# A change to a kernel

A Trainium2 kernel in Tile. Each change is traced through the code before it is run; then its result is given, and at the end why.

## The inputs

From the reference program:

~~~python
D_MODEL = 1024
BATCH = 1
SEQ = 2048
DEPTH = 1
GRID_W = 64
CTX_LEN = 256
N_MIXERS = 4
N_MOD = 6
EPS = 1e-6
FFN_HIDDEN = -(-8 * D_MODEL // (3 * 256)) * 256
GLA_HEADS = 4
GLA_QK = D_MODEL // 2
GLA_VD = D_MODEL
GLA_DK = GLA_QK // GLA_HEADS
GLA_DV = GLA_VD // GLA_HEADS
GLA_RANK = 16
GLA_GATE_NORM = 16.0
GLA_CHUNK = 64
GLA_IN = 2 * GLA_QK + GLA_VD + D_MODEL + 2 * GLA_RANK
HY_SHORT = 3
HY_BANDS = 16
HY_EMB = 1 + 2 * HY_BANDS
HY_FILTER_DIM = 64
HY_DECAY_TARGET = 1e-2
HY_FAST_DECAY = 0.3
HY_SLOW_DECAY = 1.5
ML_HEADS = 4
ML_INNER = 2 * D_MODEL
ML_DH = ML_INNER // ML_HEADS
ML_BLOCK = 4
ML_NBLOCKS = ML_INNER // ML_BLOCK
ML_CONV = 3
ML_CHUNK = 64
S5_GROUP = 16
S5_GROUPS = D_MODEL // S5_GROUP
S5_STATE = 64
S5_DT_MIN = 1e-3
S5_DT_MAX = 1e-1
N_GLA = (DEPTH + 3) // N_MIXERS
N_HY = (DEPTH + 2) // N_MIXERS
N_ML = (DEPTH + 1) // N_MIXERS
N_S5 = DEPTH // N_MIXERS
kernel_name = 'hybrid_gla_hyena_mlstm_s5_trunk'
~~~

The reference program's inputs, by name, type and shape:

~~~text
x: float32 [1, 2048, 1024]
c: float32 [1, 1024]
ctx: float32 [1, 256, 1024]
c_ctx: float32 [1024]
mod_w: float32 [1, 1024, 6144]
mod_b: float32 [1, 6144]
norm_g: float32 [1, 4, 1024]
ffn_w_in: float32 [1, 1024, 5632]
ffn_w_out: float32 [1, 2816, 1024]
gla_w_in: float32 [1, 1024, 3104]
gla_w_gate: float32 [1, 2, 16, 512]
gla_b_gate: float32 [1, 2, 512]
gla_norm_g: float32 [1, 256]
gla_w_out: float32 [1, 1024, 1024]
hy_w_in: float32 [0, 1024, 3072]
hy_conv_w: float32 [0, 3, 3072]
hy_conv_b: float32 [0, 3072]
hy_f_w1: float32 [0, 33, 64]
hy_f_b1: float32 [0, 64]
hy_f_w2: float32 [0, 64, 64]
hy_f_b2: float32 [0, 64]
hy_f_w3: float32 [0, 64, 2048]
hy_f_freq: float32 [0, 64]
hy_f_bias: float32 [0, 1024]
hy_w_out: float32 [0, 1024, 1024]
ml_w_in: float32 [0, 1024, 4096]
ml_conv_w: float32 [0, 3, 2048]
ml_conv_b: float32 [0, 2048]
ml_w_q: float32 [0, 512, 4, 4]
ml_w_k: float32 [0, 512, 4, 4]
ml_w_v: float32 [0, 512, 4, 4]
ml_w_gates: float32 [0, 2, 6144, 8]
ml_b_gates: float32 [0, 2, 8]
ml_norm_g: float32 [0, 2048]
ml_skip: float32 [0, 2048]
ml_w_out: float32 [0, 2048, 1024]
s5_lam_re: float32 [0, 2, 64, 64]
s5_lam_im: float32 [0, 2, 64, 64]
s5_log_dt: float32 [0, 2, 64]
s5_b_re: float32 [0, 64, 64, 16]
s5_b_im: float32 [0, 64, 64, 16]
s5_c_re: float32 [0, 64, 16, 64]
s5_c_im: float32 [0, 64, 16, 64]
s5_d: float32 [0, 1024]
s5_w_glu: float32 [0, 1024, 2048]
~~~

## The kernel

This version passes the check below. Parts that the changes do not touch are left out, as marked.

~~~python
from contextlib import ExitStack
import concourse.bass as bass
from concourse import mybir
from concourse.masks import make_identity
from concourse._compat import with_exitstack
F32 = mybir.dt.float32
F32R = mybir.dt.float32r
I32 = mybir.dt.int32
AF = mybir.ActivationFunctionType
ALU = mybir.AluOpType
PSUM = bass.MemoryType.PSUM
DRAM = bass.MemoryType.DRAM
D = 1024
S = 2048
SC = 256
F = 2816
H = 4
DK = 128
DV = 256
EPS = 1e-6
KT = D // 128
GT = 512
NG = S // GT
NC_ = S // 128
FT = F // 128
F_PARTS = ((0, 8), (8, 15), (15, 22))
@with_exitstack
def trunk(ctx, tc, x, cx, modw, cols, rows, consts, wqkr, wv, wglr, wgate, wout, w1, w2, out):
    nc = tc.nc
    sync = nc.sync
    st = nc.sync
    cst = ctx.enter_context(tc.tile_pool(name="cst", bufs=1))
    dram = ctx.enter_context(tc.tile_pool(name="dram", bufs=1, space=DRAM))
    q_d = [dram.tile([H, 128, GT], F32, name=f"q_d{g}") for g in range(NG)]
    k_d = [dram.tile([H, 128, GT], F32, name=f"k_d{g}") for g in range(NG + 1)]
    v_d = [dram.tile([4, 128, D], F32, name=f"v_d{g}") for g in range(NG + 1)]
    r_d = [dram.tile([KT, 128, GT], F32, name=f"r_d{g}") for g in range(NG)]
    h2_d = [dram.tile([KT, 128, GT], F32, name=f"h2_d{g}") for g in range(NG)]
    l1_d = [dram.tile([128, D], F32, name=f"l1_d{c}") for c in range(NC_)]
    op_d = [dram.tile([128, D], F32, name=f"op_d{c}") for c in range(NC_)]
    ub_d = [dram.tile([128, D], F32, name=f"ub_d{c}") for c in range(NC_)]
    qb_d = [dram.tile([128, H, 128], F32, name=f"qb_d{c}") for c in range(NC_)]
    ident = cst.tile([128, 128], F32, name="ident")
    make_identity(nc, ident)
    col = cst.tile([128, 100], F32, name="col")
    sync.dma_start(out=col, in_=cols)
    ones = cst.tile([128, 128], F32, name="ones")
    nc.gpsimd.memset(ones, 1.0)
    nhalf = cst.tile([128, 4], F32, name="nhalf")
    nc.gpsimd.memset(nhalf, -0.5)
    mcol = cst.tile([128, 3, 3, KT], F32, name="mcol")
    A_d = [dram.tile([1, D], F32, name=f"A_d{j}") for j in range(2)]
    lnDb = cst.tile([128, NC_ + 2, H, 2], F32, name="lnDb")
    fb = cst.tile([128, NC_, H], F32, name="fb")
    Tb = cst.tile([128, H, DV], F32, name="Tb")
    def split(src, hi, lo, e_hi="act"):
        if e_hi == "act":
            nc.scalar.copy(out=hi, in_=src)
        else:
            nc.vector.tensor_copy(out=hi, in_=src)
        nc.vector.tensor_sub(out=lo, in0=src, in1=hi.bitcast(F32))
    def rstd_of(pool, ss, n, width, tag):
        m = pool.tile([128, n], F32, name="m" + tag, tag="m" + tag, bufs=3)
        nc.gpsimd.tensor_scalar(out=m, in0=ss, scalar1=1.0 / width, scalar2=EPS, op0=ALU.mult, op1=ALU.add)
        rs = pool.tile([128, n], F32, name="r" + tag, tag="r" + tag, bufs=3)
        nc.gpsimd.tensor_tensor(out=rs, in0=m, in1=nhalf[:, 0:n], op=ALU.pow)
        return rs
    def mm3(ps, ahi, alo, bhi, blo, start, stop):
        nc.tensor.matmul(out=ps, lhsT=ahi, rhs=bhi, start=start, stop=False)
        nc.tensor.matmul(out=ps, lhsT=ahi, rhs=blo, start=False, stop=False)
        nc.tensor.matmul(out=ps, lhsT=alo, rhs=bhi, start=False, stop=stop)
    def norm_tile(pool, src, rtag):
        junk = pool.tile([128, D], F32, name="xh", tag="xh", bufs=4)
        ss = pool.tile([128, 1], F32, name="ss", tag="ss", bufs=3)
        nc.scalar.activation(out=junk, in_=src, func=AF.Square, accum_out=ss)
        rs = rstd_of(pool, ss, 1, float(D), rtag)
        nc.vector.tensor_scalar_mul(out=junk, in0=src, scalar1=rs[:, 0:1])
        return junk
    def transp_mod(psp, ptag, nb, xhs, k, dst, sc, sh):
        n = len(xhs)
        tp = psp.tile([128, 512], F32, name="tp", tag=ptag, bufs=nb)
        for t in range(n):
            nc.tensor.transpose(out=tp[:, 128 * t:128 * t + 128], in_=xhs[t][:, 128 * k:128 * k + 128], identity=ident)
        nc.scalar.activation(out=dst, in_=tp[:, 0:128 * n], func=AF.Identity, scale=sc, bias=sh)
    p1 = ExitStack()
    p1t = ExitStack()
    hk = p1t.enter_context(tc.tile_pool(name="hk", bufs=2, side="right"))
    wp = p1t.enter_context(tc.tile_pool(name="wp", bufs=2, side="right"))
    c1 = p1.enter_context(tc.tile_pool(name="c1", bufs=1))
    hp = p1.enter_context(tc.tile_pool(name="hp", bufs=2))
    def norm_rows(src, nt):
        xhs = []
        for t in range(nt):
            xt = hp.tile([128, D], F32, name="xt", tag="xt", bufs=2)
            sync.dma_start(out=xt, in_=src[128 * t:128 * t + 128, :])
            xhs.append(norm_tile(hp, xt, "a"))
        return xhs
    silu = cst.tile([128, 2, KT], F32, name="silu")
# ... lines 99 to 105 left out
    with tc.tile_pool(name="pro", bufs=1) as pro, tc.tile_pool(name="prop", bufs=1, space=PSUM) as prop:
        pm = [prop.tile([128, 512], F32, name=f"pm{n}") for n in range(3)]
        macc = [pro.tile([128, 512], F32, name=f"macc{a}") for a in range(2)]
        for k in range(KT):
            mw = pro.tile([128, 2048], F32, name="mw", tag="mw", bufs=4)
# ... lines 111 to 121 left out
            if k == 4:
                xh_ctx = norm_rows(cx, SC // 128)
        mrow = pro.tile([2, 1536], F32, name="mrow")
        for n in range(3):
            nc.scalar.copy(out=mrow[:, 512 * n:512 * n + 512], in_=pm[n][0:2, :])
        pmc = prop.tile([128, 16, 2], F32, name="pmc")
        pmd = prop.tile([128, 2, 4, 2], F32, name="pmd")
        for n in range(12):
            nc.tensor.transpose(out=pmc[:, n, :], in_=mrow[:, 128 * n:128 * n + 128], identity=ident[0:2, 0:2])
        for a in range(2):
            for n in range(4):
                nc.tensor.matmul(out=pmd[:, a, n, :], lhsT=macc[a][:, 128 * n:128 * n + 128], rhs=ones[:, 0:2], start=True, stop=True)
        for a in range(2):
            nc.vector.tensor_add(out=mcol[:, a, 0, :], in0=pmc[:, 0:8, a], in1=col[:, 16:24])
# ... lines 136 to 139 left out
    gp = p1.enter_context(tc.tile_pool(name="gp", bufs=1, reuse_waits="tile"))
    ps1 = p1t.enter_context(tc.tile_pool(name="ps1", bufs=1, space=PSUM, reuse_waits="tile"))
    psg = p1.enter_context(tc.tile_pool(name="psg", bufs=1, space=PSUM, reuse_waits="tile", side="right"))
    mask = [c1.tile([128, 128], I32, name=f"mask{z}") for z in range(2)]
    Mz = [c1.tile([128, 130], F32R, name=f"Mz{z}") for z in range(2)]
    Tf = gp.tile([128, H, DV], F32, name="Tf")
    wgl_hi = c1.tile([128, KT, 128], F32R, name="wgl_hi")
    wgl_lo = c1.tile([128, KT, 128], F32R, name="wgl_lo")
    glrS = [c1.tile([128, GT], F32R, name=f"glrS{i}") for i in range(2)]
    wg = [c1.tile([128, 512], F32R, name=f"wg{z}") for z in range(2)]
    def load_consts():
        ctf = hp.tile([128, D], F32, name="ctf", tag="xt", bufs=2)
        sync.dma_start(out=ctf[:, 0:516], in_=consts)
        for z in range(2):
            nc.vector.tensor_copy(out=mask[z], in_=ctf[:, 128 * z:128 * z + 128])
            nc.vector.tensor_copy(out=Mz[z], in_=ctf[:, 256 + 130 * z:256 + 130 * z + 130])
        lo = wgl_lo.rearrange("p k m -> p (k m)")
        t0 = hp.tile([128, D], F32, name="t0", tag="xt", bufs=2)
        sync.dma_start(out=t0, in_=wglr)
        split(t0, wgl_hi.rearrange("p k m -> p (k m)"), lo)
        for i in range(2):
            nc.vector.tensor_copy(out=glrS[i].rearrange("p (a b) -> p a b", b=128),
                                  in_=ones.unsqueeze(1).to_broadcast([128, 4, 128]))
        for z in range(2):
            t1 = hp.tile([128, D], F32, name="t1", tag="xt", bufs=2)
            sync.dma_start(out=t1[:, 0:512], in_=wgate[z])
            nc.vector.tensor_copy(out=wg[z], in_=t1[:, 0:512])
            nc.vector.tensor_sub(out=t1[:, 0:512], in0=t1[:, 0:512], in1=wg[z].bitcast(F32))
            nc.vector.tensor_scalar_mul(out=t1[:, 0:512], in0=t1[:, 0:512], scalar1=col[:, 99:100])
            nc.vector.scalar_tensor_tensor(out=wg[z], in0=wg[z].bitcast(F32), scalar=col[:, 98:99], in1=t1[:, 0:512],
                                           op0=ALU.mult, op1=ALU.add)
    def make_h(xhs, nt, a):
        hi = [hk.tile([128, GT], F32R, name="hhi", tag="hhi", bufs=10) for k in range(KT)]
        lo = [hk.tile([128, GT], F32R, name="hlo", tag="hlo", bufs=10) for k in range(KT)]
        n = 128 * nt
        for k in range(KT):
            hf = hp.tile([128, GT], F32, name="hf", tag="hf", bufs=2)
            transp_mod(ps1, "tp", 2, xhs, k, hf[:, 0:n], mcol[:, a, 1, k:k + 1], mcol[:, a, 0, k:k + 1])
            split(hf[:, 0:n], hi[k][:, 0:n], lo[k][:, 0:n], "dve")
        return hi, lo
    def load_w(src, tag, wpool, width=1024):
        nb = 5 if tag else 3
        w = wpool.tile([128, width], F32, name="wf" + tag, tag="wf" + tag, bufs=2)
        sync.dma_start(out=w, in_=src)
        hi = wpool.tile([128, width], F32R, name="whi" + tag, tag="whi" + tag, bufs=nb)
        lo = wpool.tile([128, width], F32R, name="wlo" + tag, tag="wlo" + tag, bufs=nb)
        split(w, hi, lo)
        return hi, lo
    ev = [0]
    def evac(dst, src):
        ev[0] += 1
        if ev[0] % 2:
            nc.scalar.copy(out=dst, in_=src)
        else:
            nc.vector.tensor_copy(out=dst, in_=src)
    def col_proj(src, h, n, dst):
        whi, wlo = load_w(src, "", wp)
        ps = ps1.tile([128, 512], F32, name="pj", tag="pj", bufs=2)
        for k in range(KT):
            mm3(ps[:, 0:n], whi[:, 128 * k:128 * k + 128], wlo[:, 128 * k:128 * k + 128], h[0][k][:, 0:n], h[1][k][:, 0:n],
                k == 0, k == KT - 1)
        sb = hk.tile([128, GT], F32, name="stg", tag="stg", bufs=2)
        evac(sb[:, 0:n], ps[:, 0:n])
        st.dma_start(out=dst, in_=sb[:, 0:n])
    def proj_v(h, g, dq, tp, cache):
        if dq not in cache or g == NG - 1:
            cache[dq] = [load_w(wv[dq, kh], "", wp) for kh in range(2)]
        pieces = cache[dq]
        ps = ps1.tile([128, 2, 256], F32, name="pj", tag="pj", bufs=2)
        for t2 in range(2):
            t = 2 * tp + t2
            for k in range(KT):
                whi, wlo = pieces[k // 4]
                ks = slice(256 * (k % 4), 256 * (k % 4) + 256)
                mm3(ps[:, t2, :], h[0][k][:, 128 * t:128 * t + 128], h[1][k][:, 128 * t:128 * t + 128],
                    whi[:, ks], wlo[:, ks], k == 0, k == KT - 1)
        sb = hk.tile([128, 2, 256], F32, name="stg", tag="stg", bufs=2)
        evac(sb, ps)
        for t2 in range(2):
            st.dma_start(out=v_d[g][2 * tp + t2, :, 256 * dq:256 * dq + 256], in_=sb[:, t2, :])
    def proj_glr(h, n, i):
        ps = ps1.tile([128, 512], F32, name="pj", tag="pj", bufs=2)
        for k in range(KT):
            mm3(ps[:, 0:n], wgl_hi[:, k, :], wgl_lo[:, k, :], h[0][k][:, 0:n], h[1][k][:, 0:n], k == 0, k == KT - 1)
        nc.vector.tensor_copy(out=glrS[i][0:96, 0:n], in_=ps[0:96, 0:n])
        nc.vector.tensor_sub(out=glrS[i][32:64, 0:n], in0=ps[32:64, 0:n], in1=glrS[i][32:64, 0:n].bitcast(F32))
    prev = {"lnDf": None}
    def gla_stages(g, i, c, first):
        is_ctx = g == NG
        gc = (NC_ + c) if is_ctx else 4 * g + c
        e = {}
        def gtile(shape, name):
            return psg.tile(shape, F32, name=name, tag="ga", bufs=4)
        def s0():
            e["kc"] = gp.tile([128, H, 128], F32, name="kc", tag="kc", bufs=1)
            sync.dma_start(out=e["kc"], in_=k_d[g][:, :, 128 * c:128 * c + 128].rearrange("h p t -> p h t"))
            if not is_ctx:
                e["qc"] = gp.tile([128, H, 128], F32, name="qc", tag="qc", bufs=1)
                sync.dma_start(out=e["qc"], in_=q_d[g][:, :, 128 * c:128 * c + 128].rearrange("h p t -> p h t"))
            e["vc"] = gp.tile([128, D], F32, name="vc", tag="vc", bufs=1)
            sync.dma_start(out=e["vc"], in_=v_d[g][c])
            e["g"] = []
            for z in range(2):
                pre = gtile([128, 512], "pre")
                nc.tensor.matmul(out=pre, lhsT=glrS[i][:, 128 * c:128 * c + 128], rhs=wg[z], start=True, stop=True)
                ab = gp.tile([128, 512], F32, name="ab", tag="ab", bufs=2)
                nc.scalar.activation(out=ab, in_=pre, func=AF.Abs)
                nc.scalar.activation(out=ab, in_=ab, func=AF.Exp, scale=-1.0)
                nc.scalar.activation(out=ab, in_=ab, func=AF.Ln, bias=1.0)
                nc.vector.scalar_tensor_tensor(out=ab, in0=pre, scalar=0.0, in1=ab, op0=ALU.min, op1=ALU.subtract)
                ghi = gp.tile([128, 512], F32R, name="ghi", tag="ghi", bufs=2)
                glo = gp.tile([128, 512], F32R, name="glo", tag="glo", bufs=2)
                split(ab, ghi, glo, "dve")
                e["g"].append((ghi, glo))
        def s1():
            e["ks"], e["qs"] = [], []
            for z in range(2):
                ghi, glo = e["g"][z]
                eq = gp.tile([128, H, 128], F32, name="eq", tag="eq", bufs=2) if not is_ctx else None
                ek = gp.tile([128, H, 128], F32, name="ek", tag="ek", bufs=2)
                lnD = gp.tile([128, H, 2], F32, name="lnDf", tag="lnDf", bufs=2) if z == 0 else lnDb[:, gc]
                last = 127 if z == 0 else 0
                for hh in range(2):
                    B = gtile([128, 2, 130], "B")
                    for h2 in range(2):
                        h = 2 * hh + h2
                        nc.tensor.matmul(out=B[:, h2, :], lhsT=ghi[:, 128 * h:128 * h + 128], rhs=Mz[z], start=True, stop=False)
                        nc.tensor.matmul(out=B[:, h2, :], lhsT=glo[:, 128 * h:128 * h + 128], rhs=Mz[z], start=False, stop=True)
                    hs = slice(2 * hh, 2 * hh + 2)
                    nc.scalar.activation(out=ek[:, hs, :], in_=B[:, :, 0:128], func=AF.Exp, scale=-1.0)
                    if not is_ctx:
                        nc.scalar.activation(out=eq[:, hs, :], in_=B[:, :, 0:128], func=AF.Exp)
                    nc.vector.tensor_copy(out=lnD[:, hs, 0:1], in_=B[:, :, 128:129])
                    nc.vector.tensor_copy(out=lnD[:, hs, 1:2], in_=B[:, :, last:last + 1])
                nc.vector.tensor_mul(out=ek, in0=e["kc"], in1=ek)
                e["ks"].append(ek)
                if not is_ctx:
                    nc.vector.scalar_tensor_tensor(out=eq, in0=e["qc"], scalar=DK ** -0.5, in1=eq, op0=ALU.mult, op1=ALU.mult)
                    e["qs"].append(eq)
                    if z == 1:
                        st.dma_start(out=qb_d[gc], in_=eq)
                if z == 0:
                    if prev["lnDf"] is not None:
                        fz = gp.tile([128, H], F32, name="fz", tag="fz", bufs=2)
                        nc.vector.tensor_add(out=fz, in0=prev["lnDf"][:, :, 1], in1=lnD[:, :, 0])
                        nc.scalar.activation(out=fz, in_=fz, func=AF.Exp)
                        e["fz"] = fz
                    prev["lnDf"] = lnD
            e["vhi"] = gp.tile([128, D], F32R, name="vhi", tag="vhi", bufs=1)
            e["vlo"] = gp.tile([128, D], F32R, name="vlo", tag="vlo", bufs=1)
            split(e["vc"], e["vhi"], e["vlo"])
        def s2():
            e["pm"] = []
            if not is_ctx:
                for z in range(2):
# ... lines 295 to 297 left out
                    p = gp.tile([128, H, 128], F32, name=f"p{z}", tag="ab", bufs=2)
# ... lines 299 to 302 left out
            for z in range(2):
# ... lines 304 to 306 left out
                khi = gp.tile([128, H, 128], F32R, name="khi", tag="khi", bufs=2)
                klo = gp.tile([128, H, 128], F32R, name="klo", tag="klo", bufs=2)
                split(kt, khi, klo)
                e["kt"].append((khi, klo))
            if not is_ctx:
                nc.vector.tensor_add(out=e["pm"][0], in0=e["pm"][0], in1=e["pm"][1])
                e["phi"] = gp.tile([128, H, 128], F32R, name="phi", tag="phi", bufs=1)
                e["plo"] = gp.tile([128, H, 128], F32R, name="plo", tag="plo", bufs=1)
                split(e["pm"][0], e["phi"], e["plo"], "dve")
                e["qhi"] = gp.tile([128, H, 128], F32R, name="qhi", tag="qhi", bufs=1)
                e["qlo"] = gp.tile([128, H, 128], F32R, name="qlo", tag="qlo", bufs=1)
                split(e["qs"][0], e["qhi"], e["qlo"], "dve")
                e["shi"] = gp.tile([128, H, DV], F32R, name="shi", tag="shi", bufs=1)
                e["slo"] = gp.tile([128, H, DV], F32R, name="slo", tag="slo", bufs=1)
# ... lines 321 to 325 left out
        def s3():
            vhi, vlo = e["vhi"], e["vlo"]
            for z in range(2):
                khi, klo = e["kt"][z]
                if z == 1 and not (is_ctx and c == 0):
                    ub = gp.tile([128, H, DV], F32, name="ub", tag="ub", bufs=1)
                for hh in range(2):
                    U = gtile([128, 2, DV], "U")
# ... lines 334 to 350 left out
                if z == 1:
                    if is_ctx and c == 1:
                        fx = gp.tile([128, H], F32, name="fx", tag="fx", bufs=1)
                        nc.vector.tensor_add(out=fx, in0=lnDb[:, NC_ + 1, :, 1], in1=lnDb[:, NC_, :, 0])
                        nc.scalar.activation(out=fx, in_=fx, func=AF.Exp)
                        for h in range(H):
                            nc.vector.scalar_tensor_tensor(out=Tb[:, h, :], in0=ub[:, h, :], scalar=fx[:, h:h + 1],
                                                           in1=Tb[:, h, :], op0=ALU.mult, op1=ALU.add)
                    elif not is_ctx:
                        st.dma_start(out=ub_d[gc], in_=ub.rearrange("p h v -> p (h v)"))
            if is_ctx:
                return
            osb = gp.tile([128, H, DV], F32, name="osb", tag="osb", bufs=1)
            for hh in range(2):
                o = gtile([128, 2, DV], "o")
                for h2 in range(2):
                    h = 2 * hh + h2
                    vs = slice(DV * h, DV * h + DV)
                    mm3(o[:, h2, :], e["phi"][:, h, :], e["plo"][:, h, :], vhi[:, vs], vlo[:, vs], True, False)
                    mm3(o[:, h2, :], e["qhi"][:, h, :], e["qlo"][:, h, :], e["shi"][:, h, :], e["slo"][:, h, :], False, True)
                nc.scalar.copy(out=osb[:, 2 * hh:2 * hh + 2, :], in_=o)
            st.dma_start(out=op_d[gc], in_=osb.rearrange("p h v -> p (h v)"))
        return [s0, s1, s2, s3]
    def proj_units(g, h, n):
        u = []
        glr = lambda: proj_glr(h, n, 1 if g == NG else g % 2)
        if g != NG:
            u.append(glr)
        cache = {}
        for hd in range(H):
            u.append(lambda hd=hd: col_proj(wqkr[4 + hd], h, n, k_d[g][hd][:, 0:n]))
        uq = [lambda hd=hd: col_proj(wqkr[hd], h, n, q_d[g][hd]) for hd in range(H)]
        if g == NG - 1:
            u += uq
            for tp in range(2):
                for dq in range(4):
                    u.append(lambda dq=dq, tp=tp: proj_v(h, g, dq, tp, cache))
        else:
            for dq in range(4):
                for tp in range(n // 256):
                    u.append(lambda dq=dq, tp=tp: proj_v(h, g, dq, tp, cache))
            if g != NG:
                u += uq
        if g != NG:
            for j in range(KT):
                u.append(lambda j=j: col_proj(wqkr[8 + j], h, GT, r_d[g][j]))
        else:
            u.append(glr)
        return u
    def mod_units():
        mp = hp
        us = []
        st8 = {}
        def accum(sg, k0):
            if k0 == 0:
                st8[sg] = mp.tile([128, D], F32, name="acc", tag="acc", bufs=1)
            acc = st8[sg]
            for k in range(k0, k0 + 1):
                mw = mp.tile([128, D], F32, name="xt", tag="xt", bufs=2)
                sync.dma_start(out=mw, in_=modw[128 * k:128 * k + 128, D * sg:D * sg + D])
                if k == 0:
                    nc.vector.tensor_scalar_mul(out=acc, in0=mw, scalar1=silu[:, 0, 0:1])
                else:
                    nc.vector.scalar_tensor_tensor(out=acc, in0=mw, scalar=silu[:, 0, k:k + 1], in1=acc,
                                                   op0=ALU.mult, op1=ALU.add)
        def finish(sg):
            acc = st8[sg]
            if sg in (2, 5):
                j = 0 if sg == 2 else 1
                b1 = mp.tile([128, D], F32, name="xt", tag="xt", bufs=2)
                sync.dma_start(out=b1, in_=rows[2 * j:2 * j + 1, :].to_broadcast([128, D]))
                for n in range(2):
                    ps = ps1.tile([128, 512], F32, name="pj", tag="pj", bufs=2)
                    nc.tensor.matmul(out=ps, lhsT=ones, rhs=acc[:, 512 * n:512 * n + 512], start=True, stop=True)
                    nc.vector.tensor_add(out=b1[:, 512 * n:512 * n + 512], in0=ps, in1=b1[:, 512 * n:512 * n + 512])
                b2 = mp.tile([128, D], F32, name="xt", tag="xt", bufs=2)
                sync.dma_start(out=b2, in_=rows[2 * j + 1:2 * j + 2, :].to_broadcast([128, D]))
                nc.vector.tensor_mul(out=b1, in0=b1, in1=b2)
                st.dma_start(out=A_d[j], in_=b1[0:1, :])
            else:
                ps = ps1.tile([128, KT, 2], F32, name="pj", tag="pj", bufs=2)
                for k in range(KT):
                    nc.tensor.matmul(out=ps[:, k, :], lhsT=acc[:, 128 * k:128 * k + 128], rhs=ones[:, 0:2], start=True, stop=True)
                nc.vector.tensor_add(out=mcol[:, 2, sg - 3, :], in0=ps[:, :, 0], in1=col[:, 16 + 8 * sg:24 + 8 * sg])
                if sg == 4:
                    nc.vector.scalar_tensor_tensor(out=mcol[:, 2, 1, :], in0=mcol[:, 2, 1, :], scalar=1.0,
                                                   in1=col[:, 80:88], op0=ALU.add, op1=ALU.mult)
        for sg in (2, 3, 4, 5):
            for k0 in range(KT):
                us.append(lambda sg=sg, k0=k0: accum(sg, k0))
            us.append(lambda sg=sg: finish(sg))
        return us
    h = make_h(xh_ctx, SC // 128, 1)
    pu = proj_units(NG, h, SC)
    for i, u in enumerate(pu):
        if i == 6:
            hn = [make_h(norm_rows(x[0:GT, :], 4), 4, 0)]
        if i == 6:
            load_consts()
        u()
    stages = []
    for c in range(2):
        stages += gla_stages(NG, 1, c, c == 0)
    gaps = (2, 1, 2, 1)
    LAST_AT = 13
    mu = []
    for g in range(NG):
        h = hn[0]
        pu = proj_units(g, h, GT)
        nq = 17
        extra = {}
        xh_n = []
        if g + 1 < NG:
            for t in range(4):
                extra[18 + t] = lambda t=t: xh_n.extend(norm_rows(x[GT * (g + 1) + 128 * t:GT * (g + 1) + 128 * t + 128, :], 1))
        if g == 1:
            mu = mod_units()
        wait = 0
        last = g == NG - 1
        if last:
            tail = pu[-3:]
            pu = pu[:-3]
        for i, u in enumerate(pu):
            u()
            if not last and i + 1 == nq:
                for c in range(4):
                    stages += gla_stages(g, g % 2, c, False)
            if i in extra:
                extra[i]()
            if mu and i >= 1:
                mu.pop(0)()
            if last:
                if i + 1 >= LAST_AT:
                    while stages:
                        stages.pop(0)()
                    for f in slots.get(i + 1 - LAST_AT, ()):
                        f()
                elif stages:
                    stages.pop(0)()
            else:
                wait -= 1
                if stages and wait <= 0:
                    ph = (len(stages) - 1) % 4
                    stages.pop(0)()
                    wait = gaps[3 - ph]
            if g == NG - 2 and i + 1 == len(pu):
                slots = {}
# ... lines 498 to 510 left out
    sp = p2.enter_context(tc.tile_pool(name="sp", bufs=2, reuse_waits="tile"))
    c2 = p2.enter_context(tc.tile_pool(name="c2", bufs=1, reuse_waits="tile"))
    ps2 = p2t.enter_context(tc.tile_pool(name="ps2", bufs=1, space=PSUM, reuse_waits="tile", side="right"))
    wo = {}
    def load_wo(ks, pool, spool):
        for k in ks:
            wo[k] = [pool.tile([128, D], F32R, name=f"wo_{n}{k}") for n in ("hi", "lo")]
        for k in ks:
            w = spool.tile([128, D], F32, name="wof", tag="xt2", bufs=2)
            sync.dma_start(out=w, in_=wout[128 * k:128 * k + 128, :])
            split(w, *wo[k])
    def back(gc):
        e = {}
        def rload(zs=(0, 1)):
            if "rt" not in e:
                e["rt"] = sp.tile([128, KT, 128], F32, name="rt", tag="rt", bufs=3)
            rt = e["rt"]
            src = r_d[gc // 4][:, :, 128 * (gc % 4):128 * (gc % 4) + 128].rearrange("k p t -> p k t")
            ks = slice(4 * zs[0], 4 * zs[-1] + 4)
            sync.dma_start(out=rt[:, ks, :], in_=src[:, ks, :])
            if len(zs) == 1:
                with tc.issue_after(last_exp):
                    nc.scalar.activation(out=rt[:, ks, :], in_=rt[:, ks, :], func=AF.Silu)
        def b0():
            ub = sp.tile([128, H, DV], F32, name="ub2", tag="ub2", bufs=2)
            sync.dma_start(out=ub.rearrange("p h v -> p (h v)"), in_=ub_d[gc])
            qb = sp.tile([128, H, 128], F32, name="qb2", tag="qb2", bufs=2)
            sync.dma_start(out=qb, in_=qb_d[gc])
            op = sp.tile([128, H, DV], F32, name="op2", tag="op2", bufs=4)
# ... lines 540 to 543 left out
            shi = sp.tile([128, H, DV], F32R, name="shi2", tag="shi2", bufs=2)
            slo = sp.tile([128, H, DV], F32R, name="slo2", tag="slo2", bufs=2)
# ... lines 546 to 550 left out
            qhi = sp.tile([128, H, 128], F32R, name="qhi2", tag="qhi2", bufs=2)
            qlo = sp.tile([128, H, 128], F32R, name="qlo2", tag="qlo2", bufs=2)
            split(qb, qhi, qlo)
            e["q"], e["s"] = (qhi, qlo), (shi, slo)
        def b1():
            (qhi, qlo), (shi, slo), op = e["q"], e["s"], e["op"]
            ss = sp.tile([128, H], F32, name="ssh", tag="ssh", bufs=3)
            on = sp.tile([128, H, DV], F32, name="on", tag="on", bufs=2)
            for hh in range(2):
                o = ps2.tile([128, 2, DV], F32, name="o2", tag="pa", bufs=4)
# ... lines 561 to 574 left out
        def mk_o():
            p = c2 if gc % 2 else c2b
            e["o"] = [p.tile([128, KT, 128], F32R, name=n, tag=n, bufs=1) for n in ("ohi", "olo")]
        def b2(zs=(0, 1)):
# ... lines 579 to 582 left out
            for kh in zs:
                ks = slice(4 * kh, 4 * kh + 4)
                tp = ps2.tile([128, 4, 128], F32, name="tp2", tag="pa", bufs=4)
# ... lines 586 to 593 left out
        def b3(n):
            ohi, olo = e["o"]
            if n == 0:
                e["y"] = sq.tile([128, D], F32, name="y2", tag="y2", bufs=2)
                e["ss2"] = sq.tile([128, 2], F32, name="ss2", tag="ss2", bufs=2)
                e["py"] = []
            ns = slice(512 * n, 512 * n + 512)
            py = ps2y.tile([128, 512], F32, name="py", tag="py", bufs=4)
            for k in range(KT):
                mm3(py, ohi[:, k, :], olo[:, k, :], wo[k][0][:, ns], wo[k][1][:, ns], k == 0, k == KT - 1)
            nc.scalar.activation(out=e["y"][:, ns], in_=py, func=AF.Square, accum_out=e["ss2"][:, n:n + 1])
            e["py"].append(py)
        def b4(xhs):
            y, ss2, pys = e["y"], e["ss2"], e["py"]
            xt = sq.tile([128, D], F32, name="xt2", tag="xt2", bufs=2)
            sync.dma_start(out=xt, in_=x[128 * gc:128 * gc + 128, :])
            sst = sq.tile([128, 1], F32, name="sst", tag="sst", bufs=2)
# ... lines 611 to 620 left out
    def h2_units(g, xhs):
        def one(k):
            hf = sq.tile([128, GT], F32, name="hf2", tag="hf2", bufs=2)
            transp_mod(ps2, "pa", 4, xhs, k, hf, mcol[:, 2, 1, k:k + 1], mcol[:, 2, 0, k:k + 1])
            st.dma_start(out=h2_d[g][k], in_=hf)
        return [lambda k=k: one(k) for k in range(KT)]
# ... lines 627 to 646 left out
    sq = p2t.enter_context(tc.tile_pool(name="sq", bufs=2, reuse_waits="tile", side="right"))
    c2b = p2.enter_context(tc.tile_pool(name="c2b", bufs=1, reuse_waits="tile", side="right"))
    ps2y = p2.enter_context(tc.tile_pool(name="ps2y", bufs=1, space=PSUM, reuse_waits="tile"))
    load_wo(range(4, KT), c2b, sq)
    A2 = sq.tile([128, D], F32, name="A2", tag="A2", bufs=1)
# ... lines 652 to 672 left out
    w3 = p3.enter_context(tc.tile_pool(name="w3", bufs=2, reuse_waits="tile"))
    h3a = p3.enter_context(tc.tile_pool(name="h3a", bufs=1, reuse_waits="tile"))
    a3 = p3.enter_context(tc.tile_pool(name="a3", bufs=1, reuse_waits="tile"))
    w4 = p3.enter_context(tc.tile_pool(name="w4", bufs=2, reuse_waits="tile"))
    r3 = {}
    def open_rest():
        for u in pend:
            u()
        p2t.close()
        r3["h"] = p3.enter_context(tc.tile_pool(name="h3b", bufs=1, reuse_waits="tile", side="right"))
        r3["y"] = p3.enter_context(tc.tile_pool(name="y3p", bufs=1, reuse_waits="tile", side="right"))
        r3["ps"] = p3.enter_context(tc.tile_pool(name="ps3o", bufs=1, space=PSUM, reuse_waits="tile", side="right"))
        r3["A5"] = r3["y"].tile([128, D], F32, name="A5", tag="A5", bufs=1)
        sync.dma_start(out=r3["A5"], in_=A_d[1].to_broadcast([128, D]))
    ps3 = p3.enter_context(tc.tile_pool(name="ps3", bufs=1, space=PSUM, reuse_waits="tile"))
    def load_h2(g):
        hl = (h3a if g % 2 else r3["h"]).tile([128, KT, 2, GT], F32R, name="h2hl", tag="h2hl", bufs=1)
        for k in range(KT):
            hf = (w3.tile([128, GT], F32, name="h2f", tag="sg", bufs=2) if g == NG - 1 and k % 2 else
                  w3.tile([128, GT], F32, name="h2f", tag="h2f", bufs=2))
            sync.dma_start(out=hf, in_=h2_d[g][k])
            split(hf, hl[:, k, 0, :], hl[:, k, 1, :], "act" if g == NG - 1 and k % 2 else "dve")
        return hl[:, :, 0, :], hl[:, :, 1, :]
    def ffn_group(g, h2):
        y, ss, nxt = [], {}, None
        for pi, (f0, f1) in enumerate(F_PARTS):
            acts = []
            for f in range(f0, f1):
                pg = ps3.tile([128, 512], F32, name="pg", tag="pgu", bufs=4)
                pu = ps3.tile([128, 512], F32, name="pu", tag="pgu", bufs=4)
# ... lines 703 to 707 left out
                alo = a3.tile([128, GT], F32R, name="alo", tag="alo", bufs=9)
                sg = w3.tile([128, GT], F32, name="sg", tag="sg", bufs=2)
                nc.scalar.activation(out=sg, in_=pg, func=AF.Silu)
                nc.vector.tensor_mul(out=sg, in0=sg, in1=pu)
                ahi = a3.tile([128, GT], F32R, name="ahi", tag="ahi", bufs=9)
# ... lines 713 to 718 left out
                if f == 2:
# ... lines 720 to 723 left out
                    y += [r3["y"].tile([128, D], F32, name="y3", tag="y3", bufs=4) for t in range(4)]
            last = pi == len(F_PARTS) - 1
            fs = list(range(f0, f1))
            for n in range(2):
                ns = slice(512 * n, 512 * n + 512)
                po = [r3["ps"].tile([128, 512], F32, name="po", tag="po", bufs=4) for t in range(4)]
                def mm_out(f, t, w):
                    ts = slice(128 * t, 128 * t + 128)
                    a = acts[f - f0]
                    mm3(po[t], a[0][:, ts], a[1][:, ts], w[0], w[1], f == f0, f == f1 - 1)
# ... lines 734 to 739 left out
                for t in range(4):
# ... lines 741 to 746 left out
                    if last:
                        if n == 0:
                            ss[t] = a3.tile([128, 3], F32, name="ss3", tag="ss3", bufs=5)
                        junk = w3.tile([128, GT], F32, name="junk", tag="sg", bufs=2)
                        nc.scalar.activation(out=junk, in_=y[t][:, ns], func=AF.Square, accum_out=ss[t][:, n:n + 1])
                        nc.vector.tensor_mul(out=y[t][:, ns], in0=y[t][:, ns], in1=r3["A5"][:, ns])
                        if n == 1:
                            gc = 4 * g + t
                            l1 = r3["y"].tile([128, D], F32, name="l13", tag="l13", bufs=2)
                            sync.dma_start(out=l1, in_=l1_d[gc])
                            nc.gpsimd.tensor_tensor(out=ss[t][:, 2:3], in0=ss[t][:, 0:1], in1=ss[t][:, 1:2], op=ALU.add)
                            rs = rstd_of(a3, ss[t][:, 2:3], 1, float(D), "z")
                            ot = r3["y"].tile([128, D], F32, name="ot", tag="ot", bufs=2)
                            nc.vector.scalar_tensor_tensor(out=ot, in0=y[t], scalar=rs[:, 0:1], in1=l1,
                                                           op0=ALU.mult, op1=ALU.add)
                            st.dma_start(out=out[128 * gc:128 * gc + 128, :], in_=ot)
        return nxt
    with tc.high_priority():
        h2 = load_h2(NG - 1)
    for g in range(NG - 1, -1, -1):
        h2 = ffn_group(g, h2)
    p3.close()
_ORDER = ["x", "cx", "modw", "cols", "rows", "consts", "wqkr", "wv", "wglr", "wgate", "wout", "w1", "w2"]
def _layout(i):
    import numpy as np
    f = np.float32
    a = {}
    a["x"] = np.ascontiguousarray(i["x"][0])
    a["cx"] = np.ascontiguousarray(i["ctx"][0])
    a["modw"] = np.ascontiguousarray(i["mod_w"][0])
    mb = i["mod_b"][0]
    ng = i["norm_g"][0]
    sel = np.zeros((2, 128), f)
    sel[0, 0:64] = 1.0
    sel[0, 96] = 1.0
    sel[1] = 1.0 - sel[0]
    a["cols"] = np.ascontiguousarray(np.concatenate(
        [i["c"][0].reshape(8, 128), i["c_ctx"].reshape(8, 128), mb.reshape(48, 128), ng.reshape(32, 128),
         i["gla_norm_g"][0].reshape(2, 128), sel], axis=0).T)
    a["rows"] = np.ascontiguousarray(np.stack([mb[2 * D:3 * D], ng[1], mb[5 * D:6 * D], ng[3]]))
    t = np.arange(128)
    tp = t[:, None]
    cs = np.zeros((128, 516), f)
    cs[:, 0:128] = -(tp <= t[None]).astype(f)
    cs[:, 128:256] = -(tp >= t[None]).astype(f)
    cs[:, 256:384] = ((tp <= t[None]).astype(f) - (tp <= 63).astype(f)) / 16
    cs[:, 384:386] = (tp <= 63).astype(f) / 16
    cs[:, 386:514] = ((tp >= t[None]).astype(f) - (tp >= 64).astype(f)) / 16
    cs[:, 514:516] = (tp >= 64).astype(f) / 16
    a["consts"] = cs
    w = i["gla_w_in"][0]
    def colp(m):
        n = m.shape[1] // 128
        return m.reshape(8, 128, n, 128).transpose(2, 1, 0, 3).reshape(n, 128, 1024)
    a["wqkr"] = np.ascontiguousarray(np.concatenate([colp(w[:, 0:1024]), colp(w[:, 2048:3072])], axis=0))
    a["wv"] = np.ascontiguousarray(
        w[:, 1024:2048].reshape(2, 4, 128, 4, 256).transpose(3, 0, 2, 1, 4).reshape(4, 2, 128, 1024))
    gl = w[:, 3072:3104].reshape(8, 128, 1, 32)
    a["wglr"] = np.ascontiguousarray(np.broadcast_to(gl, (8, 128, 4, 32)).transpose(1, 0, 2, 3).reshape(128, 1024))
    wg = np.zeros((2, 128, 512), f)
    for z in range(2):
        for r in range(3):
            wg[z, 32 * r + 16 * z:32 * r + 16 * z + 16] = i["gla_w_gate"][0, z]
        wg[z, 96] = i["gla_b_gate"][0, z]
        wg[z, 97] = i["gla_b_gate"][0, z]
    a["wgate"] = wg
    a["wout"] = np.ascontiguousarray(i["gla_w_out"][0])
    w1 = i["ffn_w_in"][0]
    a["w1"] = np.ascontiguousarray(np.stack([colp(w1[:, 0:F]), colp(w1[:, F:])], axis=1).reshape(2 * FT, 128, 1024))
    a["w2"] = np.ascontiguousarray(i["ffn_w_out"][0].reshape(FT, 128, 2, 512).transpose(2, 0, 1, 3))
    return a
def kernel(**inputs):
    import numpy as np
    import concourse.bacc as bacc
    import concourse.tile as tile
    from concourse.bass_utils import run_bass_kernel_spmd
    inputs = {n: np.asarray(v) for n, v in inputs.items()}
    arrays = _layout(inputs)
    nc = bacc.Bacc("TRN2", target_bir_lowering=False, num_devices=1)
    args = [nc.dram_tensor(n, arrays[n].shape, mybir.dt.from_np(arrays[n].dtype), kind="ExternalInput").ap()
            for n in _ORDER]
    args.append(nc.dram_tensor("out_0_dram", (S, D), F32, kind="ExternalOutput").ap())
    with tile.TileContext(nc) as tc:
# ... lines 830 to 833 left out
~~~

## The check

Each version is built for the chip and then run in the instruction-level simulator with its race detector on. The run must end, and the outputs must be finite and agree with the reference within bounds. A version can fail by a data race, a semaphore race, a deadlock, NaN or inf, wrong values, a read of memory that it has not written, or a refusal by the build. The simulator fills memory that was never written with NaN and refuses most reads of bytes that still belong to an earlier tile. Tile gives a tile its slot at its first write; tiles of one tag take their slots in the order in which the code first writes them, while other ready work may be reordered; a deadlock over slots is found when the kernel is built.

## Change 1, to the kernel above

~~~diff
--- before.py
+++ after.py
@@ -25,7 +25,7 @@
 FT = F // 128
 F_PARTS = ((0, 8), (8, 15), (15, 22))
 @with_exitstack
-def trunk(ctx, tc, x, cx, modw, cols, rows, consts, wqkr, wv, wglr, wgate, wout, w1, w2, out):
+def trunk(ctx, tc, x, cx, modw, cols, rows, consts, wqkr, wv, wvg, wgate, wout, w1, w2, out):
     nc = tc.nc
     sync = nc.sync
     st = nc.sync
@@ -143,8 +143,7 @@
     mask = [c1.tile([128, 128], I32, name=f"mask{z}") for z in range(2)]
     Mz = [c1.tile([128, 130], F32R, name=f"Mz{z}") for z in range(2)]
     Tf = gp.tile([128, H, DV], F32, name="Tf")
-    wgl_hi = c1.tile([128, KT, 128], F32R, name="wgl_hi")
-    wgl_lo = c1.tile([128, KT, 128], F32R, name="wgl_lo")
+    glt = [c1.tile([128, 128], F32R, name=f"glt{i}") for i in range(2)]
     glrS = [c1.tile([128, GT], F32R, name=f"glrS{i}") for i in range(2)]
     wg = [c1.tile([128, 512], F32R, name=f"wg{z}") for z in range(2)]
     def load_consts():
@@ -153,13 +152,8 @@
         for z in range(2):
             nc.vector.tensor_copy(out=mask[z], in_=ctf[:, 128 * z:128 * z + 128])
             nc.vector.tensor_copy(out=Mz[z], in_=ctf[:, 256 + 130 * z:256 + 130 * z + 130])
-        lo = wgl_lo.rearrange("p k m -> p (k m)")
-        t0 = hp.tile([128, D], F32, name="t0", tag="xt", bufs=2)
-        sync.dma_start(out=t0, in_=wglr)
-        split(t0, wgl_hi.rearrange("p k m -> p (k m)"), lo)
         for i in range(2):
-            nc.vector.tensor_copy(out=glrS[i].rearrange("p (a b) -> p a b", b=128),
-                                  in_=ones.unsqueeze(1).to_broadcast([128, 4, 128]))
+            nc.vector.tensor_copy(out=glt[i][:, 96:128], in_=ones[:, 0:32])
         for z in range(2):
             t1 = hp.tile([128, D], F32, name="t1", tag="xt", bufs=2)
             sync.dma_start(out=t1[:, 0:512], in_=wgate[z])
@@ -177,11 +171,25 @@
             transp_mod(ps1, "tp", 2, xhs, k, hf[:, 0:n], mcol[:, a, 1, k:k + 1], mcol[:, a, 0, k:k + 1])
             split(hf[:, 0:n], hi[k][:, 0:n], lo[k][:, 0:n], "dve")
         return hi, lo
+    def load_vg(src):
+        w = wp.tile([128, 4, 288], F32, name="wfg", tag="wf", bufs=2)
+        sync.dma_start(out=w, in_=src)
+        hi = wp.tile([128, 4, 320], F32R, name="whig", tag="whi", bufs=3)
+        lo = wp.tile([128, 4, 256], F32R, name="wlog", tag="wlo", bufs=3)
+        nc.scalar.copy(out=hi[:, :, 0:288], in_=w)
+        nc.vector.tensor_sub(out=lo, in0=w[:, :, 0:256], in1=hi[:, :, 0:256].bitcast(F32))
+        nc.vector.tensor_sub(out=hi[:, :, 288:320], in0=w[:, :, 256:288], in1=hi[:, :, 256:288].bitcast(F32))
+        return hi, lo
     def load_w(src, tag, wpool, width=1024):
         nb = 5 if tag else 3
-        w = wpool.tile([128, width], F32, name="wf" + tag, tag="wf" + tag, bufs=2)
-        sync.dma_start(out=w, in_=src)
-        hi = wpool.tile([128, width], F32R, name="whi" + tag, tag="whi" + tag, bufs=nb)
+        if wpool is wp:
+            w = wpool.tile([128, 1152], F32, name="wf", tag="wf", bufs=2)[:, 0:width]
+            sync.dma_start(out=w, in_=src)
+            hi = wpool.tile([128, 1280], F32R, name="whi", tag="whi", bufs=3)[:, 0:width]
+        else:
+            w = wpool.tile([128, width], F32, name="wf" + tag, tag="wf" + tag, bufs=2)
+            sync.dma_start(out=w, in_=src)
+            hi = wpool.tile([128, width], F32R, name="whi" + tag, tag="whi" + tag, bufs=nb)
         lo = wpool.tile([128, width], F32R, name="wlo" + tag, tag="wlo" + tag, bufs=nb)
         split(w, hi, lo)
         return hi, lo
@@ -217,12 +225,37 @@
         evac(sb, ps)
         for t2 in range(2):
             st.dma_start(out=v_d[g][2 * tp + t2, :, 256 * dq:256 * dq + 256], in_=sb[:, t2, :])
-    def proj_glr(h, n, i):
-        ps = ps1.tile([128, 512], F32, name="pj", tag="pj", bufs=2)
-        for k in range(KT):
-            mm3(ps[:, 0:n], wgl_hi[:, k, :], wgl_lo[:, k, :], h[0][k][:, 0:n], h[1][k][:, 0:n], k == 0, k == KT - 1)
-        nc.vector.tensor_copy(out=glrS[i][0:96, 0:n], in_=ps[0:96, 0:n])
-        nc.vector.tensor_sub(out=glrS[i][32:64, 0:n], in0=ps[32:64, 0:n], in1=glrS[i][32:64, 0:n].bitcast(F32))
+    def proj_vg(h, g, tp, cache):
+        if 0 not in cache or g == NG - 1:
+            cache[0] = [load_vg(wvg[kh]) for kh in range(2)]
+        pieces = cache[0]
+        i = 1 if g == NG else g % 2
+        sb = hk.tile([128, 2, 256], F32, name="stg", tag="stg", bufs=2)
+        for t2 in range(2):
+            t = 2 * tp + t2
+            ps = ps1.tile([128, 512], F32, name="pj", tag="pj", bufs=2)
+            for k in range(KT):
+                whi, wlo = pieces[k // 4]
+                hhi = h[0][k][:, 128 * t:128 * t + 128]
+                hlo = h[1][k][:, 128 * t:128 * t + 128]
+                ops = [(320, hhi, whi), (256, hhi, wlo), (288, hlo, whi)]
+                if k == KT - 1:
+                    ops = ops[1:] + ops[:1]
+                for j, (n, a, w) in enumerate(ops):
+                    nc.tensor.matmul(out=ps[:, 0:n], lhsT=a, rhs=w[:, k % 4, 0:n], start=(k == 0 and j == 0),
+                                     stop=(k == KT - 1 and j == 2))
+            evac(sb[:, t2, :], ps[:, 0:256])
+            gs = hk.tile([128, 32], F32, name="gs", tag="gs", bufs=2)
+            nc.vector.tensor_copy(out=gs, in_=ps[:, 288:320])
+            nc.vector.tensor_add(out=gs, in0=ps[:, 256:288], in1=gs)
+            nc.vector.tensor_copy(out=glt[t2][:, 0:32], in_=gs)
+            nc.vector.tensor_copy(out=glt[t2][:, 64:96], in_=gs)
+            nc.vector.tensor_sub(out=glt[t2][:, 32:64], in0=gs, in1=glt[t2][:, 0:32].bitcast(F32))
+            st.dma_start(out=v_d[g][t, :, 0:256], in_=sb[:, t2, :])
+        tps = ps1.tile([128, 512], F32, name="tpg", tag="tp", bufs=2)
+        for t2 in range(2):
+            nc.tensor.transpose(out=tps[:, 128 * t2:128 * t2 + 128], in_=glt[t2].bitcast(F32), identity=ident)
+        nc.vector.tensor_copy(out=glrS[i][:, 256 * tp:256 * tp + 256], in_=tps[:, 0:256])
     prev = {"lnDf": None}
     def gla_stages(g, i, c, first):
         is_ctx = g == NG
@@ -373,9 +406,6 @@
         return [s0, s1, s2, s3]
     def proj_units(g, h, n):
         u = []
-        glr = lambda: proj_glr(h, n, 1 if g == NG else g % 2)
-        if g != NG:
-            u.append(glr)
         cache = {}
         for hd in range(H):
             u.append(lambda hd=hd: col_proj(wqkr[4 + hd], h, n, k_d[g][hd][:, 0:n]))
@@ -384,18 +414,16 @@
             u += uq
             for tp in range(2):
                 for dq in range(4):
-                    u.append(lambda dq=dq, tp=tp: proj_v(h, g, dq, tp, cache))
+                    u.append(lambda dq=dq, tp=tp: proj_v(h, g, dq, tp, cache) if dq else proj_vg(h, g, tp, cache))
         else:
             for dq in range(4):
                 for tp in range(n // 256):
-                    u.append(lambda dq=dq, tp=tp: proj_v(h, g, dq, tp, cache))
+                    u.append(lambda dq=dq, tp=tp: proj_v(h, g, dq, tp, cache) if dq else proj_vg(h, g, tp, cache))
             if g != NG:
                 u += uq
         if g != NG:
             for j in range(KT):
                 u.append(lambda j=j: col_proj(wqkr[8 + j], h, GT, r_d[g][j]))
-        else:
-            u.append(glr)
         return u
     def mod_units():
         mp = hp
@@ -452,17 +480,17 @@
     for c in range(2):
         stages += gla_stages(NG, 1, c, c == 0)
     gaps = (2, 1, 2, 1)
-    LAST_AT = 13
+    LAST_AT = 12
     mu = []
     for g in range(NG):
         h = hn[0]
         pu = proj_units(g, h, GT)
-        nq = 17
+        nq = 16
         extra = {}
         xh_n = []
         if g + 1 < NG:
             for t in range(4):
-                extra[18 + t] = lambda t=t: xh_n.extend(norm_rows(x[GT * (g + 1) + 128 * t:GT * (g + 1) + 128 * t + 128, :], 1))
+                extra[17 + t] = lambda t=t: xh_n.extend(norm_rows(x[GT * (g + 1) + 128 * t:GT * (g + 1) + 128 * t + 128, :], 1))
         if g == 1:
             mu = mod_units()
         wait = 0
@@ -766,7 +794,7 @@
     for g in range(NG - 1, -1, -1):
         h2 = ffn_group(g, h2)
     p3.close()
-_ORDER = ["x", "cx", "modw", "cols", "rows", "consts", "wqkr", "wv", "wglr", "wgate", "wout", "w1", "w2"]
+_ORDER = ["x", "cx", "modw", "cols", "rows", "consts", "wqkr", "wv", "wvg", "wgate", "wout", "w1", "w2"]
 def _layout(i):
     import numpy as np
     f = np.float32
@@ -801,8 +829,8 @@
     a["wqkr"] = np.ascontiguousarray(np.concatenate([colp(w[:, 0:1024]), colp(w[:, 2048:3072])], axis=0))
     a["wv"] = np.ascontiguousarray(
         w[:, 1024:2048].reshape(2, 4, 128, 4, 256).transpose(3, 0, 2, 1, 4).reshape(4, 2, 128, 1024))
-    gl = w[:, 3072:3104].reshape(8, 128, 1, 32)
-    a["wglr"] = np.ascontiguousarray(np.broadcast_to(gl, (8, 128, 4, 32)).transpose(1, 0, 2, 3).reshape(128, 1024))
+    gl = w[:, 3072:3104].reshape(2, 4, 128, 32).transpose(0, 2, 1, 3)
+    a["wvg"] = np.ascontiguousarray(np.concatenate([a["wv"][0].reshape(2, 128, 4, 256), gl], axis=3))
     wg = np.zeros((2, 128, 512), f)
     for z in range(2):
         for r in range(3):
~~~

### Trace

1. The diff in order.
- `trunk` signature and `_ORDER`: `wglr` becomes `wvg`.
- `c1`: `wgl_hi` and `wgl_lo` go, and two F32R tiles `glt` [128,128] come.
- `load_consts`: the gate weight load and the full ones-fill of `glrS` go. `glt[i][:, 96:128]` is filled with ones.
- `load_vg`: new, on tags `wf`, `whi`, `wlo` of `wp`, with rows of 4x288, 4x320 and 4x256.
- `load_w`: tiles in `wp` get widths 1152 and 1280, then a slice.
- `proj_glr` becomes `proj_vg`: tags `stg`, `pj`, `gs`, `tp`; it writes `glt`, `v_d` and `glrS`.
- `proj_units`: the `glr` units go, and `dq == 0` calls `proj_vg`.
- `LAST_AT` goes 13 to 12, `nq` 17 to 16, `extra` 18+t to 17+t.
- `_layout`: `wvg` is built.

2. Layout. `gl` is (2,4,128,32) transposed to (2,128,4,32). `a["wv"][0]` is (2,128,1024), reshaped to (2,128,4,256). Joined on axis 3 they give (2,128,4,288), so `wvg[kh]` is [128,4,288] and matches the `wfg` tile. The call that passes the arguments to `trunk` is in left-out lines; `_ORDER` and the signature agree position by position.

3. Weight tiles. `wf` is 1152 = 4x288 words, `whi` 1280 = 4x320, `wlo` 1024 = 4x256, so each tag has one size. `load_vg` writes `hi[:, :, 0:288]` with the copy and 288:320 with the second subtraction, so every column of `hi` is written before a matmul reads 320 of them. `whi` has 3 slots; a `dq` keeps 2 pieces and the next `dq` loads 2 more after the last use of the old pair, as with `load_w` pairs. No cycle appears.

4. Do the matmuls of mixed width accumulate properly? At k=0 the first op has n=320 with `start=True`, which covers all columns used (1280 bytes, one 2 KiB bank). By the Trainium skill's PSUM page, `first_mm` clears the bits of the bank, then later writes add where the bit is set. The ops of 256 and 288 add on columns that the first one set. At k=7 the order is 256, 288, 320, with `stop` on the widest.

Columns 256:288 gather h_hi·g_hi + h_lo·g_hi, and 288:320 gather h_hi·g_lo. Their sum is the three-product result. In `gs` the copy and the add each take one PSUM input, so the one-PSUM-input limit of VectorE holds.

5. Rows of the gate operand. `wg` has the gate weights in rows 0:32, 32:64 and 64:96 and the bias in rows 96 and 97. `glt` columns are high part, residual, high part, then ones; transposed they become those rows. `sel` takes the rounded weight for 0:64 and 96 and the residual for the rest. The scheme is consistent, provided columns 96:128 of `glt` hold ones when the transpose runs.

6. Who writes columns 96:128, and when? The only writer is `nc.vector.tensor_copy(out=glt[i][:, 96:128], in_=ones[:, 0:32])` in `load_consts`. `proj_vg` itself writes 0:32, 64:96 and 32:64. The call is in the context loop:
`if i == 6: load_consts()` and then `u()`.

The context list, with n = 256 and `range(n // 256)` one trip, was before the change: indices 0 to 3 `col_proj`, 4 to 7 `proj_v`, 8 `glr`. So `glr` ran after `load_consts` at 6. After the change it is 0 to 3 `col_proj`, 4 `proj_vg`, 5 to 7 `proj_v`. The index in the loop was not changed.

At i=4, `u()` runs `proj_vg(h, 4, 0, cache)`. It writes columns 0:96 of `glt[0]` and `glt[1]`, then issues `nc.tensor.transpose(..., in_=glt[t2].bitcast(F32), identity=ident)`, which reads all 128 columns. The ones come two units later.

7. Could the scheduler bring the ones-copy forward? Dependencies are recorded in the order of the code; the copy follows the transpose and overwrites bytes that the transpose reads, so it is held back as a write after a read. Could another line have written those bytes? `glt` is created at the `c1` tiles, and no left-out line stands between there and this loop except inside bodies of functions (`gla_stages`, `ffn_group`, `back`) that have not yet been called. `glt` is a new tile of a single-buffer pool, each under its own name, so no earlier tile of the tag filled it either.

8. Consequence. Columns 96:128 are memory never written, which the simulator holds as NaN. The transpose reads them, and `nc.vector.tensor_copy(out=glrS[i][:, 256 * tp:...], in_=tps[:, 0:256])` carries them to `glrS[1]`, rows 96:128 at least. Nothing repairs `glrS[1]` before the context stages: the old ones-fill is gone and the context has one `tp`. Stage `s0` for the context contracts all 128 rows, so even the zero rows of `wg` against NaN give NaN in `pre`. The path reaches `Tb` and the outputs. The unwritten read comes first.

9. Remaining places. For g = 0 to 2 the units are 4 + 8 + 4 = 16 before the `r_d` projections, equal to `nq`; `extra` 17 to 20 lies below 24 units. In the last group 4 + 4 + 4 = 12 units precede `LAST_AT`, covering `tp` 0; the `slots` entries are left out. `glt` is reused across `tp` with tracked dependencies, and by g = 0 its ones are in place. The `tp` tag keeps [128,512] in 2 slots, so PSUM does not grow.

10. Weighing. The layout, widths, accumulation and counts hold. The order in the context loop does not: `proj_vg` at index 4 reads `glt[:, 96:128]` before `load_consts` at index 6, on every schedule. The forecast is a failure by a read of never-written memory, with NaN as its consequence.

Verdict before the run: it reads memory that it has not written, or goes out of bounds (chance of passing: 3 in 100).

### Result

The version produced NaN or inf.

~~~text
NonfiniteError: tpg_621 has 8192 nan elements, 25%
~~~

## Trying a fix

Steps 6 to 8 found this fault. `tpg_621` is the context's `tps`: rows 96:128 over 256 columns are 8192 elements, 25% of 128x256. The repair must order the ones-fill before the first transpose; at the creation of `glt` it no longer depends on a loop index.

~~~diff
--- before.py
+++ after.py
@@ -145,4 +145,6 @@
     Tf = gp.tile([128, H, DV], F32, name="Tf")
     glt = [c1.tile([128, 128], F32R, name=f"glt{i}") for i in range(2)]
+    for i in range(2):
+        nc.vector.tensor_copy(out=glt[i][:, 96:128], in_=ones[:, 0:32])
     glrS = [c1.tile([128, GT], F32R, name=f"glrS{i}") for i in range(2)]
     wg = [c1.tile([128, 512], F32R, name=f"wg{z}") for z in range(2)]
@@ -153,6 +155,4 @@
             nc.vector.tensor_copy(out=mask[z], in_=ctf[:, 128 * z:128 * z + 128])
             nc.vector.tensor_copy(out=Mz[z], in_=ctf[:, 256 + 130 * z:256 + 130 * z + 130])
-        for i in range(2):
-            nc.vector.tensor_copy(out=glt[i][:, 96:128], in_=ones[:, 0:32])
         for z in range(2):
             t1 = hp.tile([128, D], F32, name="t1", tag="xt", bufs=2)
~~~

The fill now precedes every `proj_vg` in code order, and `ones` is set before it, so all 128 columns of `glt` are written when the transposes read them. No later line touches 96:128. No tile is added; only the first write of the two single-slot tiles moves earlier. What remains is a fault that the NaN hid, in the mixed-width sums or the left-out `slots` lines of the last group; their printed counts agree. Chance of passing: 88 in 100.

The patched version passed the check.

The run confirms that the early ones-fill removes the NaN, and that mixed-width sums, weight slots and last-group order pass the check; the patched version was not run on a chip. It cures the fault and gives up nothing of the change, since only the fill moved. The sentence "No later line touches 96:128" holds for writes alone: the transposes read those columns. Calling `load_consts` at index 4 or earlier would be another place to mend. No run tested that.

## Why change 1 failed

The deciding rule is the stated NaN fill for unwritten memory, together with the order of the code: a copy traced after a read of the same bytes cannot supply that read. In the first kernel `proj_glr` came last in the context list, at index 8, after `load_consts` had filled `glrS` with ones.

A chip would be harmed too: `wg` holds the bias in rows 96 and 97, and the context's `glrS[1]` would multiply it by whatever bytes lay in `glt`.

The trace in hindsight. The forecast was right as to cause: steps 6 and 7 decided it. The checker named NaN in `tpg`; it did not refuse the read of `glt`, which step 8 put first.

Step 7 is false in one detail: left-out lines "inside bodies of functions (`gla_stages`, `ffn_group`, `back`)". Between the `glt` tiles and the context loop only `gla_stages` has any; the other two are defined after the loop.

The recounts hold: 16 units before `r_d`, 12 for `LAST_AT`, 1280 bytes. Step 8's spread to `Tb` was not run, since the check stopped at `tpg`. The first failure left open the widths and accumulation of steps 3 and 4 and the `slots` of step 9; the patched version keeps them all and passes.

To carry over. When a projection moves earlier in a unit list and its constant fill stays tied to a loop index such as `if i == 6`, recount both indices on the first group and check that every column the transpose reads has a writer traced earlier.
